# A change to a kernel

A Trainium2 kernel in Tile. Each change is traced through the code before it is run; then its result is given, and at the end why.

## The inputs

From the reference program:

~~~python
D_MODEL = 1024
BATCH = 1
SEQ = 512
DEPTH = 1
CHUNK = 64
HEAD_DIM = 64
N_HEADS_A = 8
N_HEADS_B = 8
WIDTH_A = N_HEADS_A * HEAD_DIM
WIDTH_B = N_HEADS_B * HEAD_DIM
LEFT_CHUNKS = 8
BAND = (LEFT_CHUNKS + 1) * CHUNK
MAX_REL = 128
N_REL = 2 * MAX_REL + 1
SB_BLOCK = 128
N_EXPERTS = 16
N_GROUPS = 4
EXPERTS_PER_GROUP = N_EXPERTS // N_GROUPS
TOP_K = 2
D_EXPERT = 512
ALPHA = (2 * DEPTH) ** 0.25
BETA_INIT = (8 * DEPTH) ** -0.25
LN_EPS = 1e-5
SPLIT_A = 3 * WIDTH_A
SPLIT_B = SPLIT_A + 3 * WIDTH_B
PROJ_COLS = SPLIT_B + 2 * D_MODEL
kernel_name = "hybrid_chunked_relpos_stickbreaking_grouped_moe_deepnorm"
_drawn_inputs = setup_inputs
def setup_inputs(seed: int = 0) -> dict:
    key = jax.random.key(seed)
    ks = jax.random.split(key, 16)
    f32 = jnp.float32
    col_scale = np.ones((PROJ_COLS,), np.float32)
    col_scale[2 * WIDTH_A:3 * WIDTH_A] = BETA_INIT
    col_scale[SPLIT_A + 2 * WIDTH_B:SPLIT_B] = BETA_INIT
    x = jax.random.normal(ks[0], (BATCH, SEQ, D_MODEL), f32)
    w_in = jax.random.normal(ks[1], (DEPTH, D_MODEL, PROJ_COLS), f32) * D_MODEL ** -0.5 * jnp.asarray(col_scale)
    rel_bias = jax.random.normal(ks[2], (DEPTH, N_HEADS_A, N_REL), f32) * 0.1
    w_up_a = jax.random.normal(ks[3], (DEPTH, WIDTH_A, D_MODEL), f32) * WIDTH_A ** -0.5 * BETA_INIT
    w_up_b = jax.random.normal(ks[4], (DEPTH, WIDTH_B, D_MODEL), f32) * WIDTH_B ** -0.5 * BETA_INIT
    w_out = jax.random.normal(ks[5], (DEPTH, D_MODEL, D_MODEL), f32) * D_MODEL ** -0.5 * BETA_INIT
    ln1_g = 1.0 + 0.02 * jax.random.normal(ks[6], (DEPTH, D_MODEL), f32)
    ln1_b = 0.02 * jax.random.normal(ks[7], (DEPTH, D_MODEL), f32)
    w_router = jax.random.normal(ks[8], (D_MODEL, N_EXPERTS), f32) * D_MODEL ** -0.5
    b_router = 0.01 * jax.random.normal(ks[9], (N_EXPERTS,), f32)
    w_gate = jax.random.normal(ks[10], (DEPTH, N_EXPERTS, D_MODEL, D_EXPERT), f32) * D_MODEL ** -0.5 * BETA_INIT
    w_up = jax.random.normal(ks[11], (DEPTH, N_EXPERTS, D_MODEL, D_EXPERT), f32) * D_MODEL ** -0.5 * BETA_INIT
    w_down = jax.random.normal(ks[12], (DEPTH, N_EXPERTS, D_EXPERT, D_MODEL), f32) * D_EXPERT ** -0.5 * BETA_INIT
    ln2_g = 1.0 + 0.02 * jax.random.normal(ks[13], (DEPTH, D_MODEL), f32)
    ln2_b = 0.02 * jax.random.normal(ks[14], (DEPTH, D_MODEL), f32)
    return {"x": x, "w_in": w_in, "rel_bias": rel_bias, "w_up_a": w_up_a, "w_up_b": w_up_b,
            "w_out": w_out, "ln1_g": ln1_g, "ln1_b": ln1_b, "w_router": w_router,
            "b_router": b_router, "w_gate": w_gate, "w_up": w_up, "w_down": w_down,
            "ln2_g": ln2_g, "ln2_b": ln2_b}
def setup_inputs(seed=0):
    import zlib
    import numpy as np
    out = dict(_drawn_inputs(seed))
    spreads = {}
    factors = {'rel_bias': 8.0, 'w_up_a': 4.006, 'b_router': 16.346, 'ln2_g': 7.529, 'ln2_b': 7.885}
    for name, (base, spread) in spreads.items():
        noise = np.random.default_rng([zlib.crc32(name.encode()), seed]).standard_normal(out[name].shape)
        drawn = base * np.exp(spread * noise) if base else spread * noise
        out[name] = __import__('jax').numpy.asarray(drawn.astype(out[name].dtype))
    for name, factor in factors.items():
        out[name] = (out[name] * factor).astype(out[name].dtype)
    return out
~~~

## The kernel

This version passes the check below. Parts that the changes do not touch are left out, as marked.

~~~python
from contextlib import ExitStack
import concourse.bass as bass
import concourse.tile as tile
from concourse import mybir
from concourse._compat import with_exitstack
F32 = mybir.dt.float32
F32R = mybir.dt.float32r
BF = mybir.dt.bfloat16
I32 = mybir.dt.int32
AF = mybir.ActivationFunctionType
OP = mybir.AluOpType
AX = mybir.AxisListType
P = 128
S = 512
D = 1024
KT = D // P
NT = S // P
HD = 64
NE = 16
DE = 512
CAP = 128
ALPHA = 2.0 ** 0.25
EPS = 1e-5
SCALE = HD ** -0.5
NEG = -1.0e30
BIG = 16384
TINY = 2.0 ** -126
NG = 8
NRAW = 23
NRAW3 = 11
AHEAD = 4
GATHERS = ((2, 3), (3, 5)), (), ((2, 3),), ((2, 3),)
RAW1 = 2
EARLY = 2
RING = 4
NXG = 2
LASTP = 180
WARM = 8
WARM3 = 4
WARM4 = 2
NWO1 = 2
@with_exitstack
def kernel_body(ctx: ExitStack, tc: tile.TileContext, xT, x, wq, wv, relr, wupa, wupb, wout,
                      ln1g, ln1b, wrt, brt, gbc, wg, wu, wd, ln2g, ln2b, out):
    nc = tc.nc
    PSUM = bass.MemoryType.PSUM
    def sb(name, bufs=1, side="left"):
        return tc.tile_pool(name=name, bufs=bufs, side=side, reuse_waits="tile")
    def ps(name):
        return tc.tile_pool(name=name, bufs=1, space=PSUM, reuse_waits="tile")
    const = ctx.enter_context(sb("const"))
    ring = ctx.enter_context(sb("ring"))
    dram = ctx.enter_context(tc.tile_pool(name="dram", bufs=1, space=bass.MemoryType.DRAM))
    ctx.enter_context(nc.allow_non_contiguous_dma(reason="row layouts"))
    x1d = dram.tile([S, D], F32, name="x1d")
    x1k = dram.tile([S, D], F32, name="x1k")
    jp = const.tile([P, P], I32, name="jp")
    nc.gpsimd.iota(jp, pattern=[[1, P]], base=0, channel_multiplier=-1)
    ident = const.tile([P, P], F32, name="ident")
    nc.vector.tensor_scalar(ident, jp, 0.0, None, op0=OP.is_equal)
    identb = const.tile([P, P], BF, name="identb")
    nc.vector.tensor_scalar(identb, jp, 0.0, None, op0=OP.is_equal)
    sbmask = const.tile([P, P], BF, name="sbmask")
    nc.vector.tensor_scalar(sbmask, jp, 0.0, NEG, op0=OP.is_ge, op1=OP.mult)
    tri = const.tile([P, P], BF, name="tri")
    nc.vector.tensor_scalar(tri, jp, 0.0, None, op0=OP.is_gt)
    mhalf = const.tile([P, 1], F32, name="mhalf")
    nc.gpsimd.memset(mhalf, -0.5)
    ones = const.tile([P, P], BF, name="ones")
    nc.gpsimd.memset(ones, 1.0)
    onesf = const.tile([P, P], F32, name="onesf")
    nc.gpsimd.memset(onesf, 1.0)
    slots = const.tile([P, P], F32, name="slots")
    nc.gpsimd.iota(slots, pattern=[[1, P]], base=1, channel_multiplier=0,
                   allow_small_or_imprecise_dtypes=True)
    off4 = const.tile([P, NT], F32, name="off4")
    nc.gpsimd.iota(off4, pattern=[[-P, NT]], base=1, channel_multiplier=0,
                   allow_small_or_imprecise_dtypes=True)
    c4 = const.tile([P, 4], F32, name="c4")
    nc.gpsimd.iota(c4, pattern=[[-1, 4]], base=4, channel_multiplier=0, allow_small_or_imprecise_dtypes=True)
    tie = const.tile([P, 4, 4], F32, name="tie")
    nc.gpsimd.iota(tie, pattern=[[-1, 4], [1, 4]], base=0, channel_multiplier=0, allow_small_or_imprecise_dtypes=True)
    nc.vector.tensor_scalar(tie, tie, 0.0, -TINY, op0=OP.is_lt, op1=OP.mult)
    tokf = const.tile([P, NT, NE], F32, name="tokf")
    nc.gpsimd.iota(tokf, pattern=[[P, NT], [0, NE]], base=BIG, channel_multiplier=1,
                   allow_small_or_imprecise_dtypes=True)
    part = const.tile([P, 1], BF, name="part")
    nc.gpsimd.iota(part, pattern=[[0, 1]], base=0, channel_multiplier=1, allow_small_or_imprecise_dtypes=True)
    aux = const.tile([P, NT], BF, name="aux")
# ... lines 90 to 92 left out
    def ko(ins):
        pe = pe_order[0] and ins.ins.engine == mybir.EngineType.PE
        return tc.keep_in_program_order(ins) if ordered[0] or pe else ins
    def split_hi(raw, eng="a"):
        hi = ring.tile([P, 1024], F32R, name="whi", bufs=RING)
        lo = ring.tile([P, 1024], F32R, name="wlo", bufs=RING)
        if eng == "a":
            ko(nc.scalar.activation(hi, raw, AF.Copy))
        else:
            ko(nc.vector.tensor_copy(hi, raw))
        return raw, hi, lo
    def split_lo(raw, hi, lo, eng="v"):
        e = nc.vector if eng == "v" else nc.gpsimd
        ko(e.tensor_tensor(lo, raw, hi.bitcast(F32), op=OP.subtract))
        return hi, lo
    def split(raw, eng="a", leng="v"):
        return split_lo(*split_hi(raw, eng), leng)
    def split_w(src):
        raw = raw1.tile([P, 1024], F32, name="raw", bufs=RAW1)
        nc.sync.dma_start(raw, src)
        return split(raw)
    def busy(o, n):
        for _ in range(n):
            ko(nc.tensor.matmul(o.rearrange("p (k f) -> p k f", k=4), ones, ones[:, None, :].to_broadcast([P, 4, P]),
                                start=True, stop=True))
    def mm3(o, ahi, alo, bhi, blo, start, stop):
        ko(nc.tensor.matmul(o, ahi, bhi, start=start, stop=False))
        ko(nc.tensor.matmul(o, ahi, blo, start=False, stop=False))
        ko(nc.tensor.matmul(o, alo, bhi, start=False, stop=stop))
    e_r1 = ExitStack()
    raw1 = e_r1.enter_context(sb("raw1", side="right"))
    e_o = ExitStack()
    opool = e_o.enter_context(sb("o", side="right"))
    e_x = ExitStack()
    xpool = e_x.enter_context(sb("xt", side="right"))
    e_g = ExitStack()
    gpool = e_g.enter_context(sb("gates", side="right"))
    e_at = ExitStack()
    at = e_at.enter_context(sb("at", side="right"))
    aps = e_at.enter_context(ps("aps"))
    xhi = xpool.tile([P, KT, S], F32R, name="xhi")
    xlo = xpool.tile([P, KT, S], F32R, name="xlo")
    VT = []
    OH = [opool.tile([P, 4, S], F32R, name=f"ohi{b}") for b in range(2)]
    OL = [opool.tile([P, 4, S], F32R, name=f"olo{b}") for b in range(2)]
    def load_x(c, first):
        raw = at.tile([P, 1024], F32, name="xr", bufs=2)
        if c == 0:
            w = raw1.tile([P, 1024], F32, name="raw", bufs=RAW1)
            hi = ring.tile([P, 1024], F32R, name="whi", bufs=RING)
            lo = ring.tile([P, 1024], F32R, name="wlo", bufs=RING)
# ... lines 144 to 160 left out
    def values(b):
        VT.append(at.tile([P, NT, 512], F32, name=f"v{b}"))
        acc = [aps.tile([P, 512], F32, name="s" if i < 2 else "tp", bufs=2) for i in range(NT)]
# ... lines 164 to 174 left out
    def project(col, done, psum=None):
        st = {}
        def step(kt):
            if kt == 0:
                st["w"] = split_w(wq[col])
                st["o"] = psum() if psum else aps.tile([P, S], F32, name="pj", bufs=3)
            hi, lo = st["w"]
            cs = slice(kt * P, (kt + 1) * P)
            mm3(st["o"], hi[:, cs], lo[:, cs], xhi[:, kt], xlo[:, kt], kt == 0, kt == KT - 1)
            if kt == KT - 1:
                done(st["o"])
        return [lambda kt=kt: step(kt) for kt in range(KT)]
    def qk_proj(b, pr):
        heads = [[], []]
        sgn = -SCALE if b == 0 else SCALE
        def q_done(pq):
            for h in range(2):
                hs = slice(h * HD, (h + 1) * HD)
                q = at.tile([P, S], F32R, name="q", bufs=4)
                nc.scalar.activation(q[0:HD], pq[hs], AF.Copy, scale=sgn)
                nc.vector.scalar_tensor_tensor(q[HD:P], pq[hs], sgn, q[0:HD].bitcast(F32),
                                               op0=OP.mult, op1=OP.subtract)
                heads[h].append(q)
        def k_done(pk):
            for h in range(2):
                hs = slice(h * HD, (h + 1) * HD)
                k1 = at.tile([P, S], F32R, name="k1", bufs=4)
                k2 = at.tile([P, S], F32R, name="k2", bufs=4)
                for z in range(2):
                    nc.scalar.activation(k1[z * HD:(z + 1) * HD], pk[hs], AF.Copy)
                for z in range(2):
                    nc.vector.tensor_tensor(k2[z * HD:(z + 1) * HD], pk[hs], k1[0:HD].bitcast(F32),
                                            op=OP.subtract)
                heads[h] += [k1, k2]
        return project(12 * b + pr, q_done), project(12 * b + 4 + pr, k_done), heads
    def scores(hd, i, mask):
        q, k1, k2 = hd
        n = (i + 1) * P
        nn = max(n, 256)
        s = aps.tile([P, S], F32, name="s", bufs=2)
        qs = q[:, i * P:(i + 1) * P]
        ko(nc.tensor.matmul(s[:, :nn], qs, k1[:, :nn], start=True, stop=False))
        ko(nc.tensor.matmul(s[:, :nn], qs, k2[:, :nn], start=False, stop=not mask))
        if mask:
            ko(nc.tensor.matmul(s[:, n - P:n], identb, sbmask, start=False, stop=True))
        return s
    class Head:
        def __init__(self, b, pr, h, hd):
            self.b, self.h, self.head, self.hd = b, h, 2 * pr + h, hd
            self.p, self.off = [], 0
        def S(self, i):
            (self.softmax if self.b == 0 else self.sticks)(i)
        def softmax(self, i):
            if i == 0:
                self.tb = at.tile([P, S], F32, name="bt", bufs=2)
# ... lines 230 to 232 left out
                self.st = at.tile([P, 3, NT], F32, name="st", bufs=2)
# ... lines 234 to 236 left out
            l = at.tile([P, S], F32, name="l", bufs=2)
            nc.vector.tensor_tensor_reduce(l[:, :n], s[:, :n], self.tb[:, S - n:], scale=1.0, scalar=-NEG,
                                           op0=OP.add, op1=OP.min, accum_out=st[:, 0, i:i + 1])
            p = at.tile([P, S], F32, name="p", bufs=6)
# ... lines 241 to 245 left out
        def sticks(self, i):
            n = (i + 1) * P
            s = scores(self.hd, i, True)
            kp = at.tile([P, S], F32, name="l", bufs=2)
            nc.scalar.activation(kp[:, :n], s[:, :n], AF.Sigmoid, scale=-1.0)
            bt = at.tile([P, S], F32, name="bt", bufs=2)
            nc.scalar.activation(bt[:, :n], s[:, :n], AF.Sigmoid)
            g = at.tile([P, S], F32, name="g", bufs=2)
            nc.vector.tensor_tensor_scan(g[:, :n][:, ::-1], kp[:, :n][:, ::-1], kp[:, :n][:, ::-1],
                                         1.0, op0=OP.mult, op1=OP.bypass)
            p = at.tile([P, S], F32, name="p", bufs=6)
# ... lines 257 to 259 left out
        def T(self, u):
            if u == 0:
                self.pT = at.tile([P, 1280], F32, name="pT", bufs=2)
            tp = aps.tile([P, S], F32, name="tp", bufs=2)
            n = S - u * P
            for k, (i, j) in enumerate([(i, u) for i in range(u, NT)] + [(3, 3)] * (u == 2)):
                ko(nc.tensor.transpose(tp[:, k * P:(k + 1) * P], self.p[i][:, j * P:(j + 1) * P], ident))
            n += P * (u == 2)
            o = self.pT[:, self.off:self.off + n]
            if (u + self.h) % 2:
                nc.scalar.activation(o, tp[:, :n], AF.Copy)
            else:
                nc.vector.tensor_copy(o, tp[:, :n])
            self.off += n
        def V(self, pv):
            hs = slice(self.h * HD, (self.h + 1) * HD)
            cs = slice(self.head * HD, (self.head + 1) * HD)
            off = 0
            for j in range(NT):
                n = S - j * P
                ko(nc.tensor.matmul(pv[hs, j * P:], VT[self.b][:, j, cs], self.pT[:, off:off + n],
                                    start=j == 0, stop=j == NT - 1))
                off += n
    logits = []
    def gate(c, b, g, psum=None):
        def done(pg):
            if phase[0]:
                nc.scalar.activation(g, pg, AF.Sigmoid)
            else:
                nc.scalar.activation(g, pg, AF.Copy)
                logits.append(g)
        return project(24 + 8 * b + c, done, psum)
    early, queue, phase = {}, [], [0]
    for n in range(NG):
        c, b = divmod(n, 2)
        early[c, b] = gpool.tile([P, S], F32, name=f"ge{n}")
        queue += gate(c, b, early[c, b])
    def run(steps, n=KT):
        for f in steps[:n]:
            f()
        del steps[:n]
    pe_order[0] = True
    pairs = [(b, pr) for b in range(2) for pr in range(4)]
    busy(aps.tile([P, S], F32, name="pv", bufs=1), WARM)
# ... lines 304 to 309 left out
    def products(k):
        b, pr = pairs[k // 2]
        if k % 2 == 0:
            pvs.append(aps.tile([P, S], F32, name="pv", bufs=1))
        heads_[k].V(pvs[-1])
        if k % 2:
            nc.scalar.activation(OH[b][:, pr], pvs[-1], AF.Copy)
            nc.vector.tensor_tensor(OL[b][:, pr], pvs[-1], OH[b][:, pr].bitcast(F32), op=OP.subtract)
    pvs = []
    for k in range(2 * len(pairs)):
# ... lines 320 to 324 left out
        H = Head(b, pr, k % 2, heads[k % 2])
        if k % 2 == 0:
            nxt = None
            if k // 2 + 1 < len(pairs):
                Q, K, nxt = qk_proj(*pairs[k // 2 + 1])
                F = [Q, K]
            else:
                F = [queue, queue]
# ... lines 333 to 357 left out
    H.T(0)
    products(14)
    run(queue, 2)
    H.T(1)
    run(queue, 2)
    H.T(2)
    run(queue, 3)
    products(15)
    run(queue, len(queue))
    pe_order[0] = False
    e_at.close()
    e_m = ExitStack()
    keep = ctx.enter_context(sb("keep"))
    raw3 = ctx.enter_context(sb("raw3"))
    x1p = e_m.enter_context(sb("x1"))
    mp = e_m.enter_context(sb("m"))
    mps = e_m.enter_context(ps("mps"))
    xn = [raw3.tile([P, D], F32, name=f"raw{NRAW + 8 + i}") for i in range(NT - 1)]
    xn.append(x1p.tile([P, D], F32, name="xn"))
    lnw = x1p.tile([P, 2, D], F32, name="lnw")
    nc.scalar.dma_start(lnw[:, 0], ln1g.to_broadcast([P, D]))
    nc.scalar.dma_start(lnw[:, 1], ln1b.to_broadcast([P, D]))
    wr = mp.tile([P, KT, NE], F32, name="wr")
    nc.scalar.dma_start(wr, wrt.rearrange("(k p) e -> p k e", p=P))
    gb = mp.tile([P, 2, KT], F32, name="gb")
    nc.scalar.dma_start(gb, gbc)
    br = mp.tile([1, NE], F32, name="br")
    nc.scalar.dma_start(br, brt)
    wrb = mp.tile([P, KT, NE], F32, name="wrb")
    nc.gpsimd.tensor_tensor(wrb, wr, gb[:, 1, :, None].to_broadcast([P, KT, NE]), op=OP.mult)
    nc.gpsimd.tensor_tensor(wr, wr, gb[:, 0, :, None].to_broadcast([P, KT, NE]), op=OP.mult)
    for i in range(NT):
        nc.scalar.dma_start(xn[i], x[i * P:(i + 1) * P])
    MH, ML = ([raw3.tile([P, KT, P], F32R, name=f"raw{NRAW + 2 * i + n}") for i in range(NT)] for n in range(2))
    rsum = mp.tile([P, 2, NE], F32, name="rsum")
    for k, t in enumerate((wr, wrb)):
        nc.vector.tensor_reduce(rsum[:, k], t.rearrange("p k e -> p e k"), axis=AX.X, op=OP.add)
    nc.vector.tensor_tensor(rsum[0:1, 1], rsum[0:1, 1], br, op=OP.add)
    pgb = mps.tile([P, 2, NE], F32, name="tx")
    nc.tensor.matmul(pgb, onesf, rsum, start=True, stop=True)
    gbw = mp.tile([P, 2, NE], F32, name="gbw")
    nc.vector.tensor_copy(gbw, pgb)
    wo = []
    for c2 in range(KT // 2):
        gates = {}
        for c in (2 * c2, 2 * c2 + 1):
            for b in range(2):
                if (c, b) in early:
                    g = early[c, b]
                else:
                    g = mp.tile([P, S], F32, name=f"g{b}", bufs=2)
                    run(gate(c, b, g, lambda: mps.tile([P, S], F32, name="a", bufs=3)))
                gates[c, b] = g
        for b, wup in enumerate((wupa, wupb)):
            hi, lo = split_w(wup[c2])
            for c in (2 * c2, 2 * c2 + 1):
                g = gates[c, b]
                pu = mps.tile([P, S], F32, name="a", bufs=3)
                for kt in range(4):
                    cs = slice(kt * 256 + (c % 2) * P, kt * 256 + (c % 2) * P + P)
                    mm3(pu, hi[:, cs], lo[:, cs], OH[b][:, kt], OL[b][:, kt], kt == 0, kt == 3)
                nc.vector.tensor_tensor(g, g, pu, op=OP.mult)
        if c2 == 3:
            wo = [split_w(wout[0, c]) for c in range(NWO1)]
        for c in (2 * c2, 2 * c2 + 1):
            m = gates[c, 0]
            nc.vector.tensor_tensor(m, m, gates[c, 1], op=OP.add)
            for i in range(NT):
                ts = slice(i * P, (i + 1) * P)
                nc.scalar.activation(MH[i][:, c], m[:, ts], AF.Copy)
                nc.vector.tensor_tensor(ML[i][:, c], m[:, ts], MH[i][:, c].bitcast(F32), op=OP.subtract)
    e_g.close()
    e_x.close()
    e_o.close()
    e_r1.close()
    rawp = ctx.enter_context(sb("raw2", side="right"))
    xgb = [keep.tile([P, D], F32, name=f"xg{j}") for j in range(NXG)]
    loaded, nbig = [], [0]
    nwo = 8 - NWO1
    lap1 = [*range(nwo, NRAW), *range(nwo), *(NRAW + n for n in range(8))]
    lap = [nwo, nwo + 1, NRAW + 10, *range(nwo + 2, NRAW), *range(nwo), *(NRAW + n for n in range(10))]
    def slot(n):
        if n < nwo:
            return n
        n -= nwo
        return lap1[n] if n < len(lap1) else lap[(n - len(lap1)) % len(lap)]
    def place(n, dt=F32):
        return (rawp if n < NRAW else raw3).tile([P, 1024], dt, name=f"raw{n}")
    def big(dt=F32):
        n = slot(nbig[0])
        nbig[0] += 1
        return place(n, dt)
    def load2(src):
        raw = big()
        nc.sync.dma_start(raw, src)
        return raw
    wo_raw = [load2(wout[c // 4, c % 4]) for c in range(NWO1, 8)]
    wo += [split(r) for r in wo_raw[:4 - NWO1]]
    stream = []
    for e in range(NE + 1):
        gu = [] if e == NE else [src[e, 2 * c * P:(2 * c + 2) * P].rearrange("(k p) f -> p k f", p=P)
# ... lines 459 to 463 left out
    def prefetch(hold=False, queue=nc.sync):
        n = len(loaded)
        if n < len(stream):
            raw = xgb[n - 2] if 2 <= n < 4 else big()
            if hold:
                ko(nc.gpsimd.memset(raw[0:1, 0:1], 0.0))
            o = raw if len(stream[n].shape) == 2 else raw.rearrange("p (k f) -> p k f", k=2)
            ko(queue.dma_start(o, stream[n]))
            loaded.append(raw)
    used = []
    def next_w(hi=False, low=None):
        n = len(used)
        k = n % 12
        if hi:
            used.append(n)
            return split_hi(loaded[n])
        pool = n < LASTP and k in (1, 4, 9)
        r = split(loaded[n], "v" if k == 3 and n > 8 else "a", low or ("g" if pool else "v"))
        used.append(n)
        if n >= 4:
            prefetch()
        return r
    po = [mps.tile([P, 512], F32, name="o", bufs=4) for _ in range(NT)]
    for c in range(4):
        hi, lo = wo[c]
        for i in range(NT):
            for k in range(2):
                kt = 2 * c + k
                ts = slice(i * P, (i + 1) * P)
                ws = slice(k * 512, (k + 1) * 512)
                mm3(po[i], MH[i][:, kt], ML[i][:, kt], hi[:, ws], lo[:, ws], kt == 0, kt == KT - 1)
    stt = [mp.tile([P, 2, 6], F32, name=f"lnst{i}") for i in range(NT)]
    def residual(i, hf, po):
        hs = slice(hf * 512, (hf + 1) * 512)
        ko(nc.vector.scalar_tensor_tensor(xn[i][:, hs], xn[i][:, hs], ALPHA, po, op0=OP.mult, op1=OP.add))
        ko(nc.vector.bn_stats(stt[i][:, hf], xn[i][:, hs]))
    for i in range(NT):
        residual(i, 0, po[i])
    wo = [split(r) for r in wo_raw[4 - NWO1:]]
    for _ in range(NRAW + NXG):
        prefetch()
    def small(name, dt=F32):
        return mp.tile([P, NT, NE], dt, name=name)
    lofs = small("lofs")
    lg = keep.tile([P, NT, NE], F32, name="lg")
    mb = keep.tile([P, NT, NE], BF, name="mb")
    pos = keep.tile([P, NT, NE], F32, name="pos")
    vmax = keep.tile([P, NT], F32, name="vmax")
    rs = keep.tile([P, NT], F32, name="rs")
    idx = keep.tile([P, NE], I32, name="idx")
    lp = mps.tile([P, 2, NT, NE], F32, name="tx")
    mvs = []
    def bc(t, n):
        return t[:, :, None].to_broadcast([P, NT, n])
    xts = {}
    def router_t(i, hf):
        tp = mps.tile([P, 512], F32, name="a", bufs=3)
        for k in range(4):
            kt = 4 * hf + k
            ko(nc.tensor.transpose(tp[:, k * P:(k + 1) * P], xn[i][:, kt * P:(kt + 1) * P], ident))
        xt = xts[i, hf] = mp.tile([P, 512], F32, name=f"g{hf}", bufs=2)
        if hf and i == NT - 1:
            for cs in (slice(0, 256), slice(256, 512)):
                ko(nc.scalar.activation(xt[:, cs], tp[:, cs], AF.Copy))
        else:
            ko(nc.scalar.activation(xt, tp, AF.Copy))
    def router_m(i, hf):
        for k in range(4):
            ko(nc.tensor.matmul(lp[:, hf, i], xts[i, hf][:, k * P:(k + 1) * P], wr[:, 4 * hf + k],
                                start=k == 0, stop=k == 3))
    def norm_stats(i):
        mv = mp.tile([P, 4], F32, name="lnmv", bufs=4)
        mvs.append(mv)
        ko(nc.vector.bn_aggr(mv[:, 0:2], stt[i].rearrange("p a b -> p (a b)")))
        ko(nc.vector.tensor_scalar(mv[:, 1:2], mv[:, 1:2], EPS, None, op0=OP.add))
        ko(nc.gpsimd.tensor_tensor(rs[:, i:i + 1], mv[:, 1:2], mhalf, op=OP.pow))
    def offset_mean(i):
        ko(nc.vector.scalar_tensor_tensor(lofs[:, i], gbw[:, 0], mvs[i][:, 0:1], lp[:, 0, i],
                                          op0=OP.mult, op1=OP.subtract))
    def offsets(i):
        mv = mvs[i]
        ko(nc.vector.tensor_tensor(mv[:, 2:3], mv[:, 1:2], rs[:, i:i + 1], op=OP.mult))
        ko(nc.vector.scalar_tensor_tensor(lofs[:, i], gbw[:, 1], mv[:, 2:3], lofs[:, i],
                                          op0=OP.mult, op1=OP.subtract))
    x1s = xn
    def norm(i):
        mv = mvs[i]
        ko(nc.vector.scalar_tensor_tensor(mv[:, 3:4], mv[:, 0:1], -1.0, rs[:, i:i + 1], op0=OP.mult, op1=OP.mult))
        ko(nc.scalar.activation(xn[i], xn[i], AF.Identity, bias=mv[:, 3:4], scale=rs[:, i:i + 1]))
        for k, op in enumerate((OP.mult, OP.add)):
            for hs in (h0, h1):
                ko(nc.gpsimd.tensor_tensor(xn[i][:, hs], xn[i][:, hs], lnw[:, k, hs], op=op))
    def store(d, i, hs=slice(0, D)):
        ko(nc.sync.dma_start(d[i * P:(i + 1) * P, hs], x1s[i][:, hs]))
    pp = mps.tile([P, NT, NE], F32, name="o", bufs=4)
    def route(i):
        v = lg[:, i].rearrange("p (g e) -> p g e", g=4)
        ko(nc.vector.tensor_tensor_reduce(lg[:, i], lp[:, 1, i], lofs[:, i], scale=1.0, scalar=NEG,
                                          op0=OP.add, op1=OP.max, accum_out=vmax[:, i:i + 1]))
        gm, en, og, d, c, rk = (mp.tile([P] + sh, F32, name=n) for n, sh in (
            ("gm", [4]), ("en", [4]), ("og", [4]), ("d", [4, 4, 4]), ("c", [4, 4, 4]), ("rk", [4, 4])))
        kk = mp.tile([P, 1], F32, name="kk")
        ko(nc.vector.tensor_reduce(gm, v, axis=AX.X, op=OP.max))
        ko(nc.vector.tensor_tensor(d, v[:, :, None, :].to_broadcast([P, 4, 4, 4]),
                                   v[:, :, :, None].to_broadcast([P, 4, 4, 4]), op=OP.subtract))
        ko(nc.vector.scalar_tensor_tensor(en, gm, vmax[:, i:i + 1], c4, op0=OP.is_equal, op1=OP.mult))
        ko(nc.vector.tensor_tensor(c, d, tie[:, None].to_broadcast([P, 4, 4, 4]), op=OP.is_gt))
        ko(nc.vector.tensor_reduce(kk, en, axis=AX.X, op=OP.max))
        ko(nc.vector.tensor_reduce(rk, c, axis=AX.X, op=OP.add))
        ko(nc.vector.tensor_scalar(og, en, kk, None, op0=OP.is_equal))
        ko(nc.vector.scalar_tensor_tensor(mb[:, i].rearrange("p (g e) -> p g e", g=4), rk, 2.0,
                                          og[:, :, None].to_broadcast([P, 4, 4]), op0=OP.is_lt, op1=OP.mult))
    def positions(i):
        ko(nc.tensor.matmul(pp[:, i], tri, mb[:, i], start=True, stop=i == 0))
        for j in range(i):
            ko(nc.tensor.matmul(pp[:, i], ones, mb[:, j], start=False, stop=j == i - 1))
        ko(nc.vector.scalar_tensor_tensor(pos[:, i], pp[:, i], 1.0, mb[:, i], op0=OP.add, op1=OP.mult))
    def slot_onehot(e, oh=None, a=0, b=NT):
        if oh is None:
            oh = (ep if e % 3 == 2 else keep).tile([P, NT, P], BF, name=f"oh{e % 3}")
        ko(nc.vector.tensor_tensor(oh[:, a:b], slots[:, None, :].to_broadcast([P, b - a, P]),
                                   pos[:, a:b, e:e + 1].to_broadcast([P, b - a, P]), op=OP.is_equal))
        return oh
    def onehot_first(a, b):
        ko(nc.vector.tensor_tensor(ohf[:, a:b], slots[:, None, :].to_broadcast([P, b - a, P]),
                                   pos[:, a:b, 0:1].to_broadcast([P, b - a, P]), op=OP.is_equal))
    def slot_rows(e, oh, pi):
        for i in range(NT):
            ko(nc.tensor.matmul(pi, oh[:, i], part, start=i == 0, stop=False))
            ko(nc.tensor.matmul(pi, oh[:, i], aux[:, i:i + 1], start=False, stop=i == NT - 1))
    def slot_tables(a, b, name="th"):
        pi = eps_.tile([P, b - a, 5], F32, name=name)
        for e in range(a, b):
            oh = lateoh.pop(e)
            for i in range(NT):
                ko(nc.tensor.matmul(pi[:, e - a], oh[:, i], wp[:, i, e], start=i == 0, stop=i == NT - 1))
        rows = keep.tile([P, b - a, 1], F32, name="rows")
        ko(nc.vector.tensor_reduce(rows, pi[:, :, 3:5], axis=AX.X, op=OP.add))
        ko(nc.vector.tensor_scalar(idx[:, a:b], rows[:, :, 0], float(BIG), None, op0=OP.add))
        ko(nc.vector.tensor_reduce(wsl[:, a:b], pi[:, :, 0:3], axis=AX.X, op=OP.add))
    lateoh = {}
    p2 = {}
    def out_proj(i, a, b):
        ts = slice(i * P, (i + 1) * P)
        if a == 0:
            p2[i] = mps.tile([P, 512], F32, name="o", bufs=4)
        for kt in range(a, b):
            hi, lo = wo[kt // 2]
            ws = slice((kt % 2) * 512, (kt % 2 + 1) * 512)
            mm3(p2[i], MH[i][:, kt], ML[i][:, kt], hi[:, ws], lo[:, ws], kt == 0, kt == KT - 1)
        if b == KT:
            residual(i, 1, p2[i])
    ordered[0] = True
    pre = []
    h0, h1 = slice(0, 512), slice(512, D)
    for i in range(NT):
        out_proj(i, 0, 2)
        if i == 0:
            router_t(0, 0)
        else:
            router_t(i - 1, 1)
            norm(i - 1)
        out_proj(i, 2, 3)
        if i == 0:
            router_m(0, 0)
            router_t(1, 0)
        else:
            router_m(i - 1, 1)
            offset_mean(i - 1)
            offsets(i - 1)
            route(i - 1)
        out_proj(i, 3, 5)
        if i == 0:
            router_m(1, 0)
            router_t(2, 0)
        elif i == 1:
            router_t(3, 0)
        if i == NT - 1:
            pre.append(next_w(hi=True))
            split_lo(*pre[0], "v")
        out_proj(i, 5, 7)
        if i < 2:
            router_m(2 + i, 0)
        if i == NT - 1:
            positions(2)
            onehot_first(2, 3)
        out_proj(i, 7, KT)
        norm_stats(i)
        if 0 < i < NT - 1:
            positions(i - 1)
        if i == 2:
            ohf = mp.tile([P, NT, P], F32, name="g0", bufs=2)
            onehot_first(0, 2)
        for n in range(EARLY):
            prefetch()
        if i == NT - 1:
            prefetch()
        if i:
            store(x1d, i - 1)
    xps = [mps.tile([P, 512], F32, name="o", bufs=4) for _ in range(2)]
    picks = [(i, kt) for i in range(NT) for kt in range(KT)]
    def pick(n):
        for _ in range(n):
            i, kt = picks.pop(0)
            ko(nc.tensor.matmul(xps[kt // 4][:, kt % 4 * P:(kt % 4 + 1) * P], xn[i][:, kt * P:(kt + 1) * P], ohf[:, i],
                                start=i == 0 and kt % 4 == 0, stop=i == NT - 1 and kt % 4 == 3))
    pick(4)
    router_t(3, 1)
    pick(4)
    offset_mean(3)
    for hs in (h1, h0):
        ko(nc.vector.scalar_tensor_tensor(x1s[3][:, hs], xn[3][:, hs], mvs[3][:, 0:1], lnw[:, 0, hs],
                                          op0=OP.subtract, op1=OP.mult))
    router_m(3, 1)
    pick(9)
    offsets(3)
    route(3)
    ko(nc.scalar.activation(x1s[3][:, h1], x1s[3][:, h1], AF.Copy, scale=rs[:, 3:4]))
    ko(nc.vector.scalar_tensor_tensor(x1s[3][:, h0], x1s[3][:, h0], rs[:, 3:4], lnw[:, 1, h0], op0=OP.mult, op1=OP.add))
    ko(nc.gpsimd.tensor_tensor(x1s[3][:, h1], x1s[3][:, h1], lnw[:, 1, h1], op=OP.add))
    for hs in (h0, h1):
        store(x1d, 3, hs)
    positions(3)
    onehot_first(3, 4)
    pc = mps.tile([P, NE], F32, name="a", bufs=3)
    for i in range(NT):
        ko(nc.tensor.matmul(pc, ones, mb[:, i], start=i == 0, stop=i == NT - 1))
    ci = keep.tile([P, 1], I32, name="ci")
    cm = mp.tile([P, 1], F32, name="cm")
    ko(nc.vector.tensor_reduce(cm, pc, axis=AX.X, op=OP.max))
    ko(nc.vector.tensor_copy(ci, cm))
    pick(15)
    moves = []
    def move(e, kind, ins):
        for e2, kind2, ins2 in moves:
            if kind2 != kind and e2 // 4 != e // 4:
                tc.declare_no_dep(ins.ins, ins2.ins, reason="rows of different groups")
        moves.append((e, kind, ins))
    def gather(e):
        move(e, "in", ko(nc.gpsimd.indirect_dma_start(
            out=xgb[e % NXG], out_offset=None, in_=x1d,
            in_offset=bass.IndirectOffsetOnAxis(ap=idx[:, e:e + 1], axis=0),
            bounds_check=S - 1, oob_is_err=False)))
    pre += [next_w(hi=True) for _ in range(3)]
    xgt = {}
    for k, eng in zip((1, 2, 3), "gvv"):
        split_lo(*pre[k], eng)
    xfirst = [place(NRAW + 8 + n, F32R).rearrange("p (k t) -> p k t", k=KT) for n in range(2)]
    for hf in range(2):
        gh, gl = xgt[0, hf] = [t[:, 4 * hf:4 * hf + 4] for t in xfirst]
        t3_ = xps[hf].rearrange("p (k t) -> p k t", k=4)
        ko(nc.scalar.activation(gh, t3_, AF.Copy))
        ko(nc.vector.tensor_tensor(gl, t3_, gh.bitcast(F32), op=OP.subtract))
        if hf == 0:
            oh1 = slot_onehot(1)
    prefetch()
    pr = keep.tile([P, NT, NE], F32, name="pr")
    ko(nc.vector.tensor_tensor(pr, lg, bc(vmax, NE), op=OP.subtract))
    ko(nc.vector.tensor_tensor(pr, pr, bc(rs, NE), op=OP.mult))
    ko(nc.scalar.activation(pr, pr, AF.Exp))
    e_m.close()
    ep = ctx.enter_context(sb("ep"))
    eps_ = ctx.enter_context(ps("eps"))
    for n in range(3):
        prefetch()
    cnt = nc.values_load(ci[0:1, 0:1], min_val=0, max_val=S)
    with tc.If(cnt > CAP):
        nc.sync.dma_start(x1k, x1d)
    wet = keep.tile([P, NE, NT], F32, name="wet")
    wp = keep.tile([P, NT, NE, 5], BF, name="wp")
    nc.gpsimd.tensor_copy(wp[:, :, :, 3], part[:, None, :].to_broadcast([P, NT, NE]))
    nc.gpsimd.tensor_copy(wp[:, :, :, 4], bc(aux, NE))
    wsl = keep.tile([P, NE], F32, name="wsl")
    def token_weights():
        sm = ep.tile([P, NT, 1], F32, name="sm")
        rest = wet.rearrange("p e t -> p t e")
        for k, out in enumerate((pr, rest)):
            ko(nc.vector.tensor_reduce(sm, pr, axis=AX.X, op=OP.add))
            ko(nc.vector.reciprocal(sm, sm))
            ko(nc.vector.scalar_tensor_tensor(out, pr, (1.0, 1.0 / ALPHA)[k], sm.to_broadcast([P, NT, NE]),
                                              op0=OP.mult, op1=OP.mult))
            if k == 0:
                ko(nc.vector.tensor_tensor(pr, pr, mb, op=OP.mult))
        for k in range(3):
            ko(nc.vector.tensor_copy(wp[:, :, :, k], rest))
            if k < 2:
                new = ep.tile([P, NT, NE], F32, name=f"rest{k}")
                ko(nc.vector.tensor_tensor(new, rest, wp[:, :, :, k], op=OP.subtract))
                rest = new
    def transpose_x(e, hf):
        gh, gl = xgt[e, hf] = [ep.tile([P, 4, P], F32R, name=n, bufs=3) for n in ("gh", "gl")]
        xg = xgb[e % NXG]
        tp = eps_.tile([P, 512], F32, name="tx")
        for k in range(4):
            kt = 4 * hf + k
            ko(nc.tensor.transpose(tp[:, k * P:(k + 1) * P], xg[:, kt * P:(kt + 1) * P], ident))
        t3_ = tp.rearrange("p (k t) -> p k t", k=4)
        ko(nc.scalar.activation(gh, t3_, AF.Copy))
        ko(nc.vector.tensor_tensor(gl, t3_, gh.bitcast(F32), op=OP.subtract))
    def weights():
        return pre.pop(0)[-2:]
    def ahead(**kw):
        if len(used) < len(stream) and len(pre) < RING - 1:
            pre.append(next_w(**kw))
    yhl = []
    def split_y(py, hf, part):
        ws = slice(hf * 512, (hf + 1) * 512)
        if part == 0:
            ko(nc.scalar.activation(yhl[0][:, ws], py[hf], AF.Copy))
            return
        ko(nc.vector.tensor_tensor(yhl[1][:, ws], py[hf], yhl[0][:, ws].bitcast(F32), op=OP.subtract))
    def down(e, hh, hl):
        py = [eps_.tile([P, 512], F32, name=f"py{j}") for j in range(2)]
        def mm(c, hf, hi, lo):
            ws = slice(hf * 512, (hf + 1) * 512)
            mm3(py[hf], hh[:, c], hl[:, c], hi[:, ws], lo[:, ws], c == 0, c == 3)
        if e == NE - 1:
            w4 = []
            for hf in range(2):
                for c in range(4):
                    if hf == 0:
                        w = pre.pop(0)
                        if c > 1:
                            split_lo(*w)
                        w4.append(w[-2:])
                    mm(c, hf, *w4[c])
                    if hf == 0:
                        ahead(hi=True)
                if hf == 0:
                    yhl.extend(big(F32R) for _ in range(2))
                    for part in range(2):
                        split_y(py, 0, part)
            return py
        for c in range(4):
            if e + 2 < NE and c in (0, 2):
                transpose_x(e + 2, c // 2)
            hi, lo = weights()
            for hf in range(2):
                mm(c, hf, hi, lo)
            ahead()
        y = ep.tile([P, D], F32, name="y")
        for hf in range(2):
            ko(nc.scalar.activation(y[:, hf * 512:(hf + 1) * 512], py[hf], AF.Copy))
        move(e, "out", ko(nc.gpsimd.indirect_dma_start(
            out=x1d, out_offset=bass.IndirectOffsetOnAxis(ap=idx[:, e:e + 1], axis=0),
            in_=y, in_offset=None, bounds_check=S - 1, oob_is_err=False, compute_op=OP.add)))
    def general():
        names = [slot(nbig[0] + n) for n in range(6)]
        nbig[0] += 6
        def at_(n, shape=None):
            t = place(names[n])
            return t if shape is None else t[:, :shape[0] * shape[1]].rearrange("p (k t) -> p k t", k=shape[0])
        with tc.If(cnt > CAP):
            ov = ep.tile([P, NT, NE], F32, name="ov")
            nc.vector.tensor_scalar(ov, pos, float(CAP), -float(BIG), op0=OP.is_gt, op1=OP.mult)
            nc.vector.tensor_tensor(ov, ov, tokf, op=OP.add)
            oi = ep.tile([P, NE, NT], I32, name="oi")
            nc.vector.tensor_copy(oi.rearrange("p e t -> p t e"), ov)
            oid = dram.tile([P, NE, NT], I32, name="oid")
            nc.gpsimd.dma_start(oid, oi)
            wed = dram.tile([P, NE, NT], F32, name="wed")
            nc.gpsimd.dma_start(wed, wet)
            with tc.For_i(0, NE, 1) as ei:
                oe = ep.tile([P, 1, NT], I32, name="oe")
                nc.gpsimd.dma_start(oe, oid[:, bass.ds(ei, 1)])
                we = ep.tile([P, 1, NT], F32, name="we")
                nc.gpsimd.dma_start(we, wed[:, bass.ds(ei, 1)])
                for i in range(NT):
                    xi = at_(0)
                    nc.gpsimd.dma_start(xi, x1k[i * P:(i + 1) * P])
                    gx = at_(1, (KT, P))
                    for hf in range(2):
                        tp = eps_.tile([P, 512], F32, name="tx")
                        for k in range(4):
                            kt = 4 * hf + k
                            nc.tensor.transpose(tp[:, k * P:(k + 1) * P], xi[:, kt * P:(kt + 1) * P], ident)
                        nc.vector.tensor_copy(gx[:, 4 * hf:4 * hf + 4], tp.rearrange("p (k t) -> p k t", k=4))
                    gu = [eps_.tile([P, DE], F32, name=f"py{j}") for j in range(2)]
                    for w, src in enumerate((wg, wu)):
                        for c in range(4):
                            wt = at_(2 + c % 2, (2, DE))
                            nc.gpsimd.dma_start(wt, src[bass.ds(ei, 1), 2 * c * P:(2 * c + 2) * P].rearrange(
                                "o (k p) f -> p (o k) f", p=P))
                            for k in range(2):
                                kt = 2 * c + k
                                nc.tensor.matmul(gu[w], gx[:, kt], wt[:, k], start=kt == 0, stop=kt == KT - 1)
                    hg = at_(4)[:, :DE]
                    nc.scalar.activation(hg, gu[0], AF.Silu)
                    nc.vector.tensor_tensor(hg, hg, gu[1], op=OP.mult)
                    tp = eps_.tile([P, 512], F32, name="tx")
                    for k in range(4):
                        nc.tensor.transpose(tp[:, k * P:(k + 1) * P], hg[:, k * P:(k + 1) * P], ident)
                    ht = at_(1, (4, P))
                    nc.vector.tensor_copy(ht, tp.rearrange("p (k t) -> p k t", k=4))
                    y = at_(5)
                    for hf in range(2):
                        yp = eps_.tile([P, 512], F32, name="th")
# ... lines 861 to 868 left out
                        nc.scalar.activation(y[:, hf * 512:(hf + 1) * 512], yp, AF.Copy,
                                             scale=we[:, 0, i:i + 1])
                    nc.gpsimd.indirect_dma_start(
                        out=x1d, out_offset=bass.IndirectOffsetOnAxis(ap=oe[:, 0, i:i + 1], axis=0),
                        in_=y, in_offset=None, bounds_check=S - 1, oob_is_err=False,
                        compute_op=OP.add)
    def hidden_last():
        hh = ep.tile([P, 4, P], F32R, name="hh")
        hl = ep.tile([P, 4, P], F32R, name="hl")
        tps = []
        for z in range(2):
            hs = slice(z * 256, (z + 1) * 256)
            ko(nc.vector.scalar_tensor_tensor(h[:, hs], pgu[1][:, hs], wsl[:, NE - 1:], h[:, hs],
                                              op0=OP.mult, op1=OP.mult))
            tps.append(eps_.tile([P, 2, P], F32, name=("th", "tx")[z]))
            for k in range(2):
                ko(nc.tensor.transpose(tps[z][:, k], h[:, hs][:, k * P:(k + 1) * P], ident))
            ko(nc.scalar.activation(hh[:, 2 * z:2 * z + 2], tps[z], AF.Copy))
        split_lo(*pre[1])
        for z in range(2):
            ks = slice(2 * z, 2 * z + 2)
            ko(nc.vector.tensor_tensor(hl[:, ks], tps[z], hh[:, ks].bitcast(F32), op=OP.subtract))
        return hh, hl
    def hidden_t(h):
        tp = eps_.tile([P, 512], F32, name="th")
        for k in range(4):
            ko(nc.tensor.transpose(tp[:, k * P:(k + 1) * P], h[:, k * P:(k + 1) * P], ident))
        hh = ep.tile([P, 4, P], F32R, name="hh")
        hl = ep.tile([P, 4, P], F32R, name="hl")
        t3_ = tp.rearrange("p (k t) -> p k t", k=4)
        ko(nc.scalar.activation(hh, t3_, AF.Copy))
        ko(nc.vector.tensor_tensor(hl, t3_, hh.bitcast(F32), op=OP.subtract))
        return hh, hl
    lnw2, base = [], []
    def final_select():
        sel = big(F32R)[:, :S]
        gid = ep.tile([P, NT + 1], F32, name="gid")
        ko(nc.vector.tensor_copy(gid[:, NT:], idx[:, NE - 1:]))
        ko(nc.vector.tensor_scalar(gid[:, :NT], off4, gid[:, NT:], None, op0=OP.add))
        for i in range(NT):
            ko(nc.vector.tensor_scalar(sel[:, i * P:(i + 1) * P], slots, gid[:, i:i + 1], None, op0=OP.is_equal))
        return sel
    def final_loads():
        for i in range(NT):
            base.append(big())
            nc.sync.dma_start(base[i], x1d[i * P:(i + 1) * P])
        lnw2.extend(big() for _ in range(2))
    for e in range(NE):
        pgu = [eps_.tile([P, DE], F32, name=n, bufs=2) for n in ("pg", "pu")]
        for c in range(8):
            if c == 2 and e:
                hid = hidden_t(h)
            if e == 0 and c in (4, 6):
                transpose_x(1, c // 2 - 2)
            if c == AHEAD and e:
                down(e - 1, *hid)
            late = e + 4 < NE
            if e == 0 and c == 1:
                pi = eps_.tile([P, 1], F32, name="th")
                slot_rows(1, oh1, pi)
                ko(nc.vector.tensor_scalar(idx[:, 1:2], pi, float(BIG), None, op0=OP.add))
                gather(1)
            if e == 0 and c == 1:
                token_weights()
            if e == 0 and c == 2:
                lateoh[0] = slot_onehot(0)
                lateoh[2] = slot_onehot(2)
            if e == 0 and c == 4:
                lateoh[1] = oh1
                slot_tables(0, 3)
                gather(2)
                lateoh[3] = slot_onehot(3)
            if e == 0 and c == 6:
                slot_tables(3, 4)
            if e == 1 and c == 2:
                slot_tables(4, 5, "tx")
            if c == 6 and late and e:
                slot_tables(e + 4, e + 5)
            hi, lo = weights()
            gh, gl = xgt[e, c // 4]
            for k in range(2):
                kt = c // 2 * 2 + k
                ws = slice(k * 512, (k + 1) * 512)
                mm3(pgu[c % 2], gh[:, kt % 4], gl[:, kt % 4], hi[:, ws], lo[:, ws], kt == 0, kt == KT - 1)
            last = e == NE - 1
            if c == (6 if last else 7):
                h = ep.tile([P, DE], F32, name="h")
                ko(nc.scalar.activation(h, pgu[0], AF.Silu))
            if c == 7 and not last:
                ko(nc.vector.scalar_tensor_tensor(h, pgu[1], wsl[:, e:e + 1], h, op0=OP.mult, op1=OP.mult))
            ahead(hi=last and c > 5)
            if e == NE - 1 and c == 1:
                sel = final_select()
            if c == (3 if e else 7) and late:
                lateoh[e + 4] = slot_onehot(e + 4)
            for n in GATHERS[e % 4] if e else ((3, 7),):
                if c == n[1] and e + n[0] < NE:
                    gather(e + n[0])
            if last and c == 5:
                ordered[0] = False
                general()
                ordered[0] = True
                final_loads()
    busy(eps_.tile([P, 512], F32, name="py1"), WARM3)
    hid = hidden_last()
    busy(eps_.tile([P, 512], F32, name="py1"), WARM4)
    py = down(NE - 1, *hid)
    pf, xos = {}, []
    mvs = [ep.tile([P, 8], F32, name="mv", bufs=4) for _ in range(NT)]
    sqs = [big() for _ in range(2)]
    def combine(i, hf):
        ws = slice(hf * 512, (hf + 1) * 512)
        if hf == 0:
            pf[i, hf] = eps_.tile([P, 512], F32, name=("pg", "pu")[i % 2], bufs=2)
        else:
            pf[i, hf] = eps_.tile([P, 512], F32, name=("th", "tx", "py0", "py1")[i])
        for n in range(2):
            ko(nc.tensor.matmul(pf[i, hf], sel[:, i * P:(i + 1) * P], yhl[n][:, ws], start=n == 0, stop=n == 1))
    def norm_add(i, hf):
        ws = slice(hf * 512, (hf + 1) * 512)
        mv = mvs[i]
        ko(nc.vector.tensor_tensor_reduce(base[i][:, ws], pf[i, hf], base[i][:, ws], scale=1.0, scalar=0.0,
                                          op0=OP.add, op1=OP.add, accum_out=mv[:, hf:hf + 1]))
        if hf == 0:
            ko(nc.gpsimd.tensor_scalar(mv[:, 5:6], mv[:, 0:1], -2.0 / D, 1.0, op0=OP.mult, op1=OP.mult))
    def norm_mean(i):
        mv = mvs[i]
        ko(nc.gpsimd.tensor_scalar(mv[:, 2:3], mv[:, 0:1], mv[:, 1:2], -1.0 / D, op0=OP.add, op1=OP.mult))
    def norm_square(i, hf):
        mv = mvs[i]
        ws = slice(hf * 512, (hf + 1) * 512)
        ko(nc.scalar.activation(sqs[i % 2][:, ws], base[i][:, ws], AF.Square, bias=mv[:, 5:6],
                                accum_out=mv[:, 3 + hf:4 + hf]))
        if hf == 1:
            ko(nc.scalar.activation(mv[:, 6:7], mv[:, 5:6], AF.Square, bias=mv[:, 2:3], scale=-1.0))
    def norm_gain(i):
        xos.append(big())
        ko(nc.vector.scalar_tensor_tensor(xos[i], base[i], mvs[i][:, 2:3], lnw2[0], op0=OP.add, op1=OP.mult))
    def norm_dev(i):
        mv = mvs[i]
        ko(nc.gpsimd.tensor_scalar(mv[:, 3:4], mv[:, 3:4], mv[:, 4:5], 1.0 / D, op0=OP.add, op1=OP.mult))
        ko(nc.gpsimd.tensor_scalar(mv[:, 3:4], mv[:, 3:4], mv[:, 6:7], EPS / ALPHA ** 2, op0=OP.subtract, op1=OP.add))
        ko(nc.gpsimd.tensor_tensor(mv[:, 7:8], mv[:, 3:4], mhalf, op=OP.pow))
    def norm_out(i, hf, eng):
        xo = xos[i]
        ws = slice(hf * 512, (hf + 1) * 512)
        rstd = mvs[i][:, 7:8]
        if eng == "g":
            ko(nc.scalar.activation(xo[:, ws], xo[:, ws], AF.Copy, scale=rstd))
            ko(nc.gpsimd.tensor_tensor(xo[:, ws], xo[:, ws], lnw2[1][:, ws], op=OP.add))
        else:
            ko(nc.vector.scalar_tensor_tensor(xo[:, ws], xo[:, ws], rstd, lnw2[1][:, ws], op0=OP.mult, op1=OP.add))
        ko((nc.scalar if i == 1 else nc.sync).dma_start(out[i * P:(i + 1) * P, ws], xo[:, ws]))
# ... lines 1022 to 1063 left out
        for hf in range(2):
            norm_out(i, hf, "v")
def kernel(x, w_in, rel_bias, w_up_a, w_up_b, w_out, ln1_g, ln1_b, w_router, b_router,
# ... lines 1067 to 1078 left out
    def up(a):
        return c(a[0].reshape(4, P, 4, 256).transpose(2, 1, 0, 3)).reshape(4, P, 1024)
# ... lines 1081 to 1090 left out
    for name, a in host.items():
        arrays[f"in_{name}_dram"] = a
        args.append(nc.dram_tensor(f"in_{name}_dram", a.shape, mybir.dt.from_np(a.dtype),
                                   kind="ExternalInput").ap())
    args.append(nc.dram_tensor("out_0_dram", (S, D), F32, kind="ExternalOutput").ap())
# ... lines 1096 to 1100 left out
~~~

## The check

Each version is built for the chip and then run in the instruction-level simulator with its race detector on. The run must end, and the outputs must be finite and agree with the reference within bounds. A version can fail by a data race, a semaphore race, a deadlock, NaN or inf, wrong values, a read of memory that it has not written, or a refusal by the build. The simulator fills memory that was never written with NaN and refuses most reads of bytes that still belong to an earlier tile. Tile gives a tile its slot at its first write; tiles of one tag take their slots in the order in which the code first writes them, while other ready work may be reordered; a deadlock over slots is found when the kernel is built. The race detector takes semaphore waits and drains, with what follows from them, as order. Queue order serves between TensorE's matmuls and transposes, except in the row-tile case below; on another engine it does not order a compute instruction's write after an earlier compute instruction's read, whatever the distance. It also counts as data races, when nothing orders them, two engines on one PSUM bank and 32-partition quadrant, reads included; two matmuls from different row tiles of one tiling mode into one bank and quadrant; and two Pool instructions in which different Q7 cores both read or both write the same 16 partitions, the cores being counted from each operand's start partition. A wait on an engine's compute instruction covers its earlier compute instructions. Most reads of SBUF or PSUM bytes last written under another tensor's name are refused, padding included.

## Change 1, to the kernel above

~~~diff
--- before.py
+++ after.py
@@ -26,9 +26,11 @@
 BIG = 16384
 TINY = 2.0 ** -126
 NG = 8
-NRAW = 23
+NRAW = 24
+GB = 1
 NRAW3 = 11
 AHEAD = 4
+SPX = 1
 GATHERS = ((2, 3), (3, 5)), (), ((2, 3),), ((2, 3),)
 RAW1 = 2
 EARLY = 2
@@ -405,7 +407,7 @@
                 if (c, b) in early:
                     g = early[c, b]
                 else:
-                    g = mp.tile([P, S], F32, name=f"g{b}", bufs=2)
+                    g = mp.tile([P, S], F32, name=f"g{b}", bufs=GB)
                     run(gate(c, b, g, lambda: mps.tile([P, S], F32, name="a", bufs=3)))
                 gates[c, b] = g
         for b, wup in enumerate((wupa, wupb)):
@@ -521,7 +523,7 @@
         for k in range(4):
             kt = 4 * hf + k
             ko(nc.tensor.transpose(tp[:, k * P:(k + 1) * P], xn[i][:, kt * P:(kt + 1) * P], ident))
-        xt = xts[i, hf] = mp.tile([P, 512], F32, name=f"g{hf}", bufs=2)
+        xt = xts[i, hf] = mp.tile([P, 512], F32, name=f"g{hf}", bufs=GB)
         if hf and i == NT - 1:
             for cs in (slice(0, 256), slice(256, 512)):
                 ko(nc.scalar.activation(xt[:, cs], tp[:, cs], AF.Copy))
@@ -652,7 +654,7 @@
         if 0 < i < NT - 1:
             positions(i - 1)
         if i == 2:
-            ohf = mp.tile([P, NT, P], F32, name="g0", bufs=2)
+            ohf = mp.tile([P, NT, P], F32, name="g0", bufs=GB)
             onehot_first(0, 2)
         for n in range(EARLY):
             prefetch()
@@ -750,14 +752,16 @@
                 new = ep.tile([P, NT, NE], F32, name=f"rest{k}")
                 ko(nc.vector.tensor_tensor(new, rest, wp[:, :, :, k], op=OP.subtract))
                 rest = new
+    xtp = {}
     def transpose_x(e, hf):
-        gh, gl = xgt[e, hf] = [ep.tile([P, 4, P], F32R, name=n, bufs=3) for n in ("gh", "gl")]
         xg = xgb[e % NXG]
-        tp = eps_.tile([P, 512], F32, name="tx")
+        tp = xtp[e, hf] = eps_.tile([P, 512], F32, name="tx")
         for k in range(4):
             kt = 4 * hf + k
             ko(nc.tensor.transpose(tp[:, k * P:(k + 1) * P], xg[:, kt * P:(kt + 1) * P], ident))
-        t3_ = tp.rearrange("p (k t) -> p k t", k=4)
+    def split_x(e, hf):
+        gh, gl = xgt[e, hf] = [ep.tile([P, 4, P], F32R, name=f"{n}{hf}") for n in ("gh", "gl")]
+        t3_ = xtp.pop((e, hf)).rearrange("p (k t) -> p k t", k=4)
         ko(nc.scalar.activation(gh, t3_, AF.Copy))
         ko(nc.vector.tensor_tensor(gl, t3_, gh.bitcast(F32), op=OP.subtract))
     def weights():
@@ -797,6 +801,8 @@
         for c in range(4):
             if e + 2 < NE and c in (0, 2):
                 transpose_x(e + 2, c // 2)
+                if c == 0:
+                    split_x(e + 2, 0)
             hi, lo = weights()
             for hf in range(2):
                 mm(c, hf, hi, lo)
@@ -916,10 +922,14 @@
     for e in range(NE):
         pgu = [eps_.tile([P, DE], F32, name=n, bufs=2) for n in ("pg", "pu")]
         for c in range(8):
+            if c == SPX and e:
+                split_x(e, 1)
             if c == 2 and e:
                 hid = hidden_t(h)
             if e == 0 and c in (4, 6):
                 transpose_x(1, c // 2 - 2)
+                if c == 4:
+                    split_x(1, 0)
             if c == AHEAD and e:
                 down(e - 1, *hid)
             late = e + 4 < NE
@@ -940,8 +950,8 @@
                 lateoh[3] = slot_onehot(3)
             if e == 0 and c == 6:
                 slot_tables(3, 4)
-            if e == 1 and c == 2:
-                slot_tables(4, 5, "tx")
+            if e == 1 and c == 1:
+                slot_tables(4, 5)
             if c == 6 and late and e:
                 slot_tables(e + 4, e + 5)
             hi, lo = weights()
~~~

### Trace

1. The diff, hunk by hunk.
 - Constants: `NRAW` goes from 23 to 24. This renumbers the `raw{n}` tags, `lap1`, `lap` and the initial prefetch count. `GB = 1` and `SPX = 1` are new.
 - Gate tiles `g{b}` in pool `m`, [P, 512] F32: `bufs` goes from 2 to 1.
 - `router_t`: `xt` under tags `g0`/`g1`, `bufs` from 2 to 1.
 - `ohf` under tag `g0`, `bufs` from 2 to 1.
 - `transpose_x` is cut in two. `split_x` writes tags `gh0`, `gh1`, `gl0`, `gl1` (one slot each, formerly `gh`/`gl` with three) from PSUM tag `tx`.
 - `down`: `split_x(e + 2, 0)` follows the first transpose.
 - Expert loop: `split_x(e, 1)` at c = 1, and `split_x(1, 0)` at e = 0, c = 4.
 - `slot_tables(4, 5)` moves from e = 1, c = 2, tag `tx`, to c = 1, tag `th`.

2. Space. `raw2` grows by one [P, 1024] F32 tile, 4096 bytes per partition. While `m` is open, tags `g0` and `g1` each lose one 2048-byte slot, so `m` shrinks by 4096 bytes. Later `ep` held 2 x 3 x 2048 = 12288 bytes for `gh`/`gl` and now holds 4 x 2048 = 8192, which is 4096 less. Both phases balance to the byte.

3. Raw slots. Does the new numbering put a load on a live tile? `nwo` = 6 and `lap1` has 18 + 6 + 8 = 32 entries. The 26 initial prefetches take 24 big tiles, slots 6..23 then 0..5. Slots 0..5 held `wo_raw`, and every `split` of those is written earlier. The two prefetches at i = 0 then take `raw24` and `raw25`, which are `MH[0]` and `ML[0]`, after `out_proj(0, 7, KT)`. At i = 3 the extra prefetch takes `lap[0]` = 6, whose `loaded[0]` was read by `pre[0]`. `lap` has 3 + 16 + 6 + 10 = 35 distinct entries. The 21 big tiles from `sel` on sit at lap positions 18 to 38, so none meets another of the 21. The position of `sel` corresponds to stream index 192, whose slot last held index 157, long consumed by expert 15. The renumbering holds.

4. Gate tiles, early part. `NG = 8` makes `early` hold (c, b) for c = 0..3 in `gpool`. So c2 = 0 and c2 = 1 never touch `g0` or `g1` of `mp`. For c2 = 2 the loop runs c = 4 and 5, b = 0 and 1, and takes from `mp`: g0#1 for (4,0), g1#1 for (4,1), g0#2 for (5,0), g1#2 for (5,1). Each is first written in `done` by `nc.scalar.activation(g, pg, ...)`, whichever branch `phase` selects.

5. Are g0#1 and g0#2 live together? g0#1 is still needed by `nc.vector.tensor_tensor(g, g, pu, op=OP.mult)`, by `m + gates[c, 1]`, and by the `MH`/`ML` writes for c = 4. In program order all of these come after g0#2's first write. With one slot, g0#2's activation must wait for them. That is not yet a cycle: `ordered[0]` and `pe_order[0]` are False here, so `ko` keeps no program order and the c = 4 work might be scheduled first.

6. Can that work go first? The other resource is PSUM tag `a`, `bufs=3`. Its tiles, in code order: a1 = gate (4,0), a2 = gate (4,1), a3 = gate (5,0), a4 = gate (5,1), then from `for b, wup`: a5 = pu(b 0, c 4), a6 = pu(b 0, c 5), a7 = pu(b 1, c 4), a8 = pu(b 1, c 5). First writes of one tag go in that order.
 - a1 and a2 are read into g0#1 and g1#1 and released.
 - a3 is filled, but its only reader is the activation into g0#2, which has no slot. a3 stays held.
 - a4 is filled, and its reader writes g1#2, which also has no slot. a4 stays held.
 - a5 takes the third slot. `g0#1 *= a5` runs and a5 is released.
 - a6 takes that slot. Its reader is `g0#2 *= a6`, which needs g0#2 written. a6 stays held.
 - a7 needs a slot, and all three are held by a3, a4 and a6.

7. Does anything release one of them? a3 and a6 need g0#2, so they need g0#1 released. g0#1's release needs `tensor_tensor(m, m, gates[4, 1])`, which reads g1#1 after `g1#1 *= a7`. a4 needs g1#2, so it needs g1#1 released, whose last uses are that same multiply and sum. Both paths lead to a7, and a7 waits for a3, a4 or a6. The cycle is closed. a7 cannot be first written before a6 because they share a tag, and delaying a3 or a4 only delays everything behind them in that tag.

8. Could this be a miscount that would also hit `bufs=2`? With two slots g0#2 and g1#2 have their own space, so a3, a4 and a6 drain at once and a7 proceeds. The old value is exactly the number of gate tiles live at once per tag, and the reduction removes it.

9. Router use of `g0`/`g1`. `router_t(1, 0)` at i = 0 follows `router_m(0, 0)`. `router_t(2, 0)` follows `router_m(1, 0)`. At i = 1 `router_t(0, 1)` takes `g1`, read by `router_m(0, 1)`, and `router_t(3, 0)` comes after `router_m(2, 0)`? `router_m(2, 0)` sits at i = 0, after `out_proj(0, 5, 7)`, so yes. `router_m(3, 0)` is at i = 1, and `ohf` takes `g0` only at i = 2. These lifetimes do not overlap.

10. `split_x` and `tx`. `transpose_x(e + 1, 1)` fills `tx` in the `down` of iteration e, and `split_x(e + 1, 1)` reads it at the next c = 1. Between them `slot_tables` runs only under `th`, and no `tx` tile intervenes. `gh0` for expert e + 1 is written at c = 4 of iteration e, after the c = 0..3 matmuls that read the old one. `gh1` is written at c = 1, after c = 4..7 of the expert before, and is read from c = 4.

11. `slot_tables(4, 5)` at e = 1, c = 1: `lateoh[4]` was made at e = 0, c = 7. The `th` tile is reduced by VectorE before `hidden_t` takes `th` at c = 2, and no earlier VectorE instruction waits on that transpose. `gather(4)` comes at e = 2, c = 3, after `idx[:, 4:5]`.

12. Weighing. The expert-loop hunks and the renumbering hold by the printed lines. The single-slot gate tiles with the three-slot tag `a` form a cycle at c2 = 2 on every schedule. The forecast is a slot deadlock, expected to be found when the kernel is built.

Verdict before the run: it deadlocks (chance of passing: 4 in 100).

### Result

The version deadlocked.

~~~text
DeadlockException: Deadlock detected!
Tile g0_2716 (needed by I-2748, InstActivation from kernel.py::289) is waiting for a slot of tag 'g0' (without tag= or offset=, a tile's tag is its name) of pool 'm' (bufs=1); all of that tag's slots are held by g0_2650.
Tile g1_2749 (needed by I-2781, InstActivation from kernel.py::289) is waiting for a slot of tag 'g1' (without tag= or offset=, a tile's tag is its name) of pool 'm' (bufs=1); all of that tag's slots are held by g1_2683.
Tile a_2822 (needed by I-2823, InstMatmult from kernel.py::121) is waiting for a slot of tag 'a' (without tag= or offset=, a tile's tag is its name) of pool 'mps' (bufs=3); all of that tag's slots are held by a_2723, a_2756, a_2802.
Tile whi_2970 (needed by I-2972, InstActivation from kernel.py::102) is waiting for a slot of tag 'whi' (without tag= or offset=, a tile's tag is its name) of pool 'ring' (bufs=4); all of that tag's slots are held by whi_2818, whi_2871, whi_2904, whi_2937.
Tile raw_3034 (needed by I-3035, InstDMACopy from kernel.py::114) is waiting for a slot of tag 'raw' (without tag= or offset=, a tile's tag is its name) of pool 'raw1' (bufs=2); all of that tag's slots are held by raw_2968, raw_3000.
If the tiles on a line above must be live at the same time, raise bufs= for their tag or give some of them another tag.
  line 1106, in kernel: with tile.TileContext(nc, schedule_with_timeline_sim=True) as tc:
~~~

## Trying a fix

Steps 5 to 7 found it: `g0_2716` and `g1_2749` wait behind `g0_2650` and `g1_2683`, while `a_2723`, `a_2756`, `a_2802` block `a_2822`. A repair must finish one column's gates before the next column's; reordering does this within the single slots.

~~~diff
--- before.py
+++ after.py
@@ -411,7 +411,8 @@
                     run(gate(c, b, g, lambda: mps.tile([P, S], F32, name="a", bufs=3)))
                 gates[c, b] = g
-        for b, wup in enumerate((wupa, wupb)):
-            hi, lo = split_w(wup[c2])
-            for c in (2 * c2, 2 * c2 + 1):
+            if c % 2 == 0:
+                wups = [split_w(wup[c2]) for wup in (wupa, wupb)]
+            for b in range(2):
+                hi, lo = wups[b]
                 g = gates[c, b]
                 pu = mps.tile([P, S], F32, name="a", bufs=3)
@@ -420,7 +421,6 @@
                     mm3(pu, hi[:, cs], lo[:, cs], OH[b][:, kt], OL[b][:, kt], kt == 0, kt == 3)
                 nc.vector.tensor_tensor(g, g, pu, op=OP.mult)
-        if c2 == 3:
-            wo = [split_w(wout[0, c]) for c in range(NWO1)]
-        for c in (2 * c2, 2 * c2 + 1):
+            if c == KT - 1:
+                wo = [split_w(wout[0, n]) for n in range(NWO1)]
             m = gates[c, 0]
             nc.vector.tensor_tensor(m, m, gates[c, 1], op=OP.add)
~~~

Each column now creates its gates, multiplies, sums and writes `MH`/`ML` before the next column writes `g0` or `g1`, so program order needs one slot per tag. The two up-weight pairs stay live through the second column's gates; with one gate pair they take three of four ring slots. At the end two `wo` pairs follow their last use. No space is added. The remaining risk is a fault in the expert loop that the deadlock hid. Chance of passing: 88 in 100.

The patched version passed the check.

The run confirms that one slot per gate tag is enough once each column is finished before the next. It was made in the simulator, not on a chip, and tests no hunk alone. The patch cures the fault and keeps the whole change. It gives up filling the second column's gates while the first's are live. A separate two-slot gate pool, closed before `raw2` opens, is another place to mend, if its space fits. The try's words that a repair must finish one column's gates before the next column's are therefore too strict: a repair must only let the tile `a_2822` get a slot.

## Why change 1 failed

The deciding rule is stated with the check, and the message shows it at work: first writes of one tag follow code order, and a slot comes free only after its tile's last use. A c2 outside `early` made four gate tiles before the first was last read. With one slot per gate tag, the second column's gates stayed in two of the three slots of tag `a`, and the product for `g0_2716` took the third, so `a_2822`, on which the release of both gate slots depends, found none. Before the change `bufs=2` on `g0` and `g1` gave all four gate tiles a slot and let every tile of tag `a` drain.

On a chip. The build stops while the instructions are being ordered, so no program exists and nothing reaches a chip.

The trace in hindsight. Steps 4 to 7 decided it, and the message confirms them. Step 8 gives the right protection in the older code, two slots per tag. Recounted and correct: 32 and 35 entries in `lap1` and `lap`, 24 big tiles in 26 prefetches, lap position 18 for `sel`, 21 big tiles from `sel` on, 12288 against 8192 bytes. Step 3's index 192, and with it position 18, rests on the partly omitted `stream` list, and the count of 21 on the calls in the omitted lines 1022 to 1063. The doubts of steps 3 and 9 to 11 (renumbering, router reuse of `g0`/`g1`, `split_x`, the moved `slot_tables`) are settled for the simulator by the patched version, which keeps those edits, though no run tested them alone. The trace named no second fault, and none showed.

To carry over. When `bufs` of a tag is lowered, count the tiles of that tag that one loop trip makes before the first is last read. Then follow the PSUM tag that feeds them, in first-write order, to see whether blocked readers hold every slot the releasing work needs.
